# A change to a kernel

A Trainium2 kernel in Tile. Each change is traced through the code before it is run; then its result is given, and at the end why.

## The inputs

From the reference program:

~~~python
D_MODEL = 1024
BATCH = 1
SEQ = 256
DEPTH = 1
CHUNK = 64
Q_BLOCK = 128
SB_HEADS = 8
SB_HEAD_DIM = 64
SB_WIDTH = SB_HEADS * SB_HEAD_DIM
RW_HEADS = 8
RW_HEAD_DIM = 64
RW_WIDTH = RW_HEADS * RW_HEAD_DIM
W_LORA = 64
A_LORA = 64
G_LORA = 128
GN_EPS = RW_HEAD_DIM * 1e-5
N_BRANCH = 2
SB_COLS = 3 * SB_WIDTH
RW_COLS = 3 * RW_WIDTH + W_LORA + A_LORA + G_LORA
GATE_COLS = N_BRANCH * D_MODEL
IN_COLS = SB_COLS + RW_COLS + GATE_COLS
D_FF = ((8 * D_MODEL + 3 * 256 - 1) // (3 * 256)) * 256
RMS_EPS = 1e-6
MEM_LEN = 256
ATT_WIDTH = D_MODEL // 2
HEAD_DIM = 64
N_ATT_HEADS = ATT_WIDTH // HEAD_DIM
CONV_WIDTH = D_MODEL - ATT_WIDTH
CONV_K = 3
DILATED_PATTERNS = ((128, 1), (512, 4), (2048, 16))
N_MEM_HEADS = 4
MEM_HEAD_DIM = D_MODEL // N_MEM_HEADS
D_FF_2 = 4 * D_MODEL
NORM_EPS = 1e-6
NEG_INF = -1e30
IN_COLS_2 = 3 * ATT_WIDTH + 3 * CONV_WIDTH
_drawn_inputs = setup_inputs
def setup_inputs(seed=0):
    out = dict(first_inputs(seed))
    for name, value in second_inputs(seed + 1).items():
        if name != "x":
            out[name + "_2"] = value
    return out
def setup_inputs(seed=0):
    import zlib
    import numpy as np
    out = dict(_drawn_inputs(seed))
    spreads = {}
    factors = {'lnx_b': 4.558,
     'g_mix_2': 6.088,
     'g_attn_out_2': 8.0,
     'g_conv_out_2': 8.0,
     'g_xattn_2': 8.0,
     'g_mem_2': 8.0,
     'g_mlp_2': 7.439,
     'g_final_2': 2.725}
    for name, (base, spread) in spreads.items():
        noise = np.random.default_rng([zlib.crc32(name.encode()), seed]).standard_normal(out[name].shape)
        drawn = base * np.exp(spread * noise) if base else spread * noise
        out[name] = __import__('jax').numpy.asarray(drawn.astype(out[name].dtype))
    for name, factor in factors.items():
        out[name] = (out[name] * factor).astype(out[name].dtype)
    return out
~~~

## The kernel

This version passes the check below. Parts that the changes do not touch are left out, as marked.

~~~python
import math
from contextlib import ExitStack
import concourse.bass as bass
import concourse.tile as tile
from concourse import mybir
from concourse._compat import with_exitstack
F32 = mybir.dt.float32
F32R = mybir.dt.float32r
BF16 = mybir.dt.bfloat16
AF = mybir.ActivationFunctionType
ALU = mybir.AluOpType
AX = mybir.AxisListType
PSUM = bass.MemoryType.PSUM
DRAM = bass.MemoryType.DRAM
P = 128
T = 256
D = 1024
KC = D // P
KS = 4
FFN_FIRST = [("w_ffn_gate", 0), ("w_ffn_up", 0), ("w_ffn_gate", 1), ("w_ffn_up", 1)]
SW = KS * 256
AHEAD = 3
T2 = 4
HD = 64
NH = 8
NP = NH // 2
CH = 64
FF = 2816
NEG = -1e30
EPS = 1e-6
GN_EPS = HD * 1e-5
VECS = [
    ("norm_mix_pre", 8), ("b_gate", 16), ("mu_rw", 14), ("a0", 4), ("k_k", 4), ("k_a", 4),
    ("r_k", 4), ("lnx_w", 4), ("lnx_b", 4), ("norm_mix_post", 8), ("norm_ffn_pre", 8),
    ("norm_ffn_post", 8), ("g_mix_2", 8), ("conv_w_2", 12), ("g_attn_out_2", 4),
    ("g_conv_out_2", 4), ("g_xattn_2", 8), ("g_mem_2", 8), ("g_mlp_2", 8), ("g_final_2", 8),
]
VOFF = {}
_o = 0
for _n, _c in VECS:
    VOFF[_n] = _o
    _o += _c
NVEC = _o
CONSTS = [
# ... lines 45 to 48 left out
COFF = {}
# ... lines 50 to 53 left out
NCST = _o
NRES = COFF["eyeT"][0]
WEIGHTS = {
    "w_rw": (1024, 1792), "w_sb": (1024, 1536), "w_gate": (1024, 2048), "w_sb_out": (512, 1024),
    "w_rw_out": (512, 1024), "w_o": (1024, 1024), "w_ffn_gate": (1024, FF),
    "w_ffn_up": (1024, FF), "w_ffn_down": (FF, 1024), "w_in_2": (1024, 3072),
    "w_out_2": (1024, 1024), "w_q_mem_2": (1024, 1024), "w_kv_mem_2": (1024, 2048),
    "w_o_mem_2": (1024, 1024), "w_up_2": (1024, 4096), "w_down_2": (4096, 1024),
}
def slabs(rows, cols):
    out, off = [], 0
    for c in range(0, cols, 256):
        for k in range(0, rows // P, KS):
            m = min(KS, rows // P - k)
            out.append((off, k, m, c))
            off += P * m * 256
    return out
def blocks(name):
    return -(-(WEIGHTS[name][0] // P) // KS)
class Net:
    def __init__(self, ctx, tc, io, dbg=None):
        self.tc, self.nc, self.io = tc, tc.nc, io
        self.dbg = dbg
        self.last_table = None
        self.queue, self.ready = [], []
        nc = self.nc
        pool = lambda name, bufs=1, **k: ctx.enter_context(tc.tile_pool(name=name, bufs=bufs, **k))
        self.keep = pool("keep")
        self.pr = pool("wraw", 3)
        self.ph = pool("whi", 4)
        self.pl = pool("wlo", 4)
        self.cst = self.keep.tile([P, NRES], F32, name="cst")
        self.vec = self.keep.tile([P, NVEC], F32, name="vec")
        self.xh = self.keep.tile([P, KC, T], F32R, name="xh")
        self.xl = self.keep.tile([P, KC, T], F32R, name="xl")
        self.zh = self.keep.tile([P, NP, T], F32R, name="zh")
        self.zl = self.keep.tile([P, NP, T], F32R, name="zl")
    def psum(self, ctx, **bufs):
        for k, b in bufs.items():
            p = ctx.enter_context(self.tc.tile_pool(name=f"{k}{b}", bufs=b, space=PSUM, reuse_waits="tile"))
            setattr(self, "p" + k, p)
    def c(self, name):
        o, n = COFF[name]
        return self.cst[:, o:o + n]
    def load_c(self, pool, name):
        o, w = COFF[name]
        t = pool.tile([P, w], F32, name=name)
        self.nc.scalar.dma_start(t, self.io["cst"][:, o:o + w])
        return t
    def v(self, name, i):
        o = VOFF[name] + i
        return self.vec[:, o:o + 1]
    def dump(self, name, ap):
        if self.dbg is not None:
            self.dbg(self, name, ap)
    def _chain(self, ins):
        if self.last_table is not None:
            self.tc.add_manual_dep(
                ins.ins, self.last_table.name,
                mybir.DependencyInfo(mybir.DependencyClass.NoSync, mybir.DependencyReason.DATA),
                reason="table order")
        self.last_table = ins.ins
    def table(self, name):
        self._chain(self.nc.scalar.preload_act_table_set(name))
    def act(self, out, in_, func, **k):
        self._chain(self.nc.scalar.activation(out, in_, func, **k))
    def plan(self, *items):
        for name, groups in items:
            self.queue += [(name, g * blocks(name) + b) for g in groups for b in range(blocks(name))]
    def plan_together(self, *groups, then=()):
        for b in range(blocks(groups[0][0])):
            if b == 1:
                self.plan(*then)
            self.queue += [(name, g * blocks(name) + b) for name, g in groups]
    def fetch(self, ahead):
        while self.queue and len(self.ready) < ahead:
            name, i = self.queue.pop(0)
            self.ready.append((name, i, self.slab(name, i)))
    def slab(self, name, i):
# ... lines 133 to 135 left out
        raw = self.pr.tile([P, SW], F32, tag="wraw", name="wraw")
        hi = self.ph.tile([P, SW], F32R, tag="whi", name="whi")
        lo = self.pl.tile([P, SW], F32R, tag="wlo", name="wlo")
# ... lines 139 to 144 left out
    def group(self, name, g, xh, xl, tok=False, ps=None):
        ps = self.bank() if ps is None else ps
        for b in range(blocks(name)):
            self.block(ps, name, g, b, xh, xl, tok)
        return ps
    def together(self, groups, xh, xl, between=None):
        banks = [self.bank() for _ in groups]
        for b in range(blocks(groups[0][0])):
            if b == 1 and between is not None:
                between()
            for ps, (name, g) in zip(banks, groups):
                self.block(ps, name, g, b, xh, xl, False)
        return banks
    def bank(self):
        return self.pmm.tile([P, 2, T], F32, tag="mm", name="mm")
    def block(self, ps, name, g, b, xh, xl, tok):
        per = blocks(name)
        self.fetch(AHEAD)
        which, i, (hi, lo, k0, m) = self.ready.pop(0)
        if isinstance(xh, list):
# ... lines 165 to 169 left out
                for t, (w, a) in enumerate(((hi, xh), (hi, xl), (lo, xh))):
                    first = b == 0 and c == 0 and k == 0 and t == 0
                    last = b == per - 1 and c == 1 and k == m - 1 and t == 2
                    if tok:
                        lhsT, rhs = a[:, k0 + k, cc], w[:, k, :]
                    else:
                        lhsT, rhs = w[:, k, cc], a[:, k0 + k, :]
                    self.nc.tensor.matmul(ps[:, c, :], lhsT, rhs, start=first, stop=last,
                                          skip_group_check=True)
    def ax(self, name):
        return self.pax.tile([P, 512], F32, tag="ax", name=name)
    def sx(self, name):
        return self.psx.tile([P, 512], F32, tag="sx", name=name)
    def mm(self, out, lhsT, rhs, start=True, stop=True):
        self.nc.tensor.matmul(out, lhsT, rhs, start=start, stop=stop, skip_group_check=True)
    def split(self, src, hi, lo):
        self.nc.scalar.copy(hi, src)
        self.nc.vector.tensor_sub(lo, src, hi.bitcast(F32))
    def rstd(self, pool, src, width, tag):
        return self.rstd_sum(pool, [self.squares(pool, src)], width, tag)
    def sumsq(self, pool, s, acc):
        sq = pool.tile([P, 2, T], F32, tag="t2", name="sq", bufs=T2)
        self.nc.scalar.activation(sq, s, AF.Square)
        if acc is None:
            return sq
        a2 = pool.tile([P, 2, T], F32, tag="t2", name="sqa", bufs=T2)
        self.nc.vector.tensor_add(a2, acc, sq)
        return a2
    def rstd_sum(self, pool, parts, width, tag, square=None):
        ps = self.ax("ssum")
        for i, p in enumerate(parts):
            self.mm(ps[:, :T], self.ones, p, start=i == 0)
        lg = pool.tile([P, T], F32, tag="t1", name="lg", bufs=1)
        r = pool.tile([P, T], F32, tag=tag, name=tag)
        self.act(lg, ps[:, :T], AF.Ln, bias=self.eps, scale=1.0 / width)
        self.act(r, lg, AF.Exp, scale=-0.5)
        if square is not None:
            self.act(square, lg, AF.Exp, scale=-1.0)
        return r
    def rstd_tok(self, pool, acc, width):
        pr = self.ax("rtok")
        for t in range(2):
            self.mm(pr[:, t:t + 1], acc[:, t * P:(t + 1) * P], self.ones[:, 0:1], start=t == 0)
        rt = pool.tile([P, 2], F32, name="rt")
        self.act(rt, pr[:, 0:2], AF.Ln, bias=self.eps, scale=1.0 / width)
        self.act(rt, rt, AF.Exp, scale=-0.5)
        return rt
    def scaled(self, src, gname, hi, lo, first=0):
        for i, s in enumerate(src, first):
            for j in range(2):
                k, g = 2 * i + j, self.v(gname, 2 * i + j)
                self.nc.scalar.activation(hi[:, k, :], s[:, j, :], AF.Copy, scale=g)
                self.nc.vector.scalar_tensor_tensor(lo[:, k, :], s[:, j, :], g, hi[:, k, :].bitcast(F32),
                                                    op0=ALU.mult, op1=ALU.subtract)
    def squares(self, pool, src):
        acc = None
        for s in src:
            acc = self.sumsq(pool, s, acc)
        return self.folded(acc)
    def halves(self, pool, s):
        sq = self.sumsq(pool, s, None)
        return [sq[:, 0, :], sq[:, 1, :]]
    def folded(self, acc):
        self.nc.vector.tensor_add(acc[:, 0, :], acc[:, 0, :], acc[:, 1, :])
        return acc[:, 0, :]
    def normed(self, pool, src, r, gname, hi, lo):
        for i, s in enumerate(src):
            h = pool.tile([P, 2, T], F32, tag="t2", name="nh", bufs=T2)
            for j in range(2):
                self.nc.vector.scalar_tensor_tensor(
                    h[:, j, :], s[:, j, :], self.v(gname, 2 * i + j), r, op0=ALU.mult, op1=ALU.mult)
            self.split(h, hi[:, 2 * i:2 * i + 2, :], lo[:, 2 * i:2 * i + 2, :])
def pair(t):
    return t.rearrange("p (o t) -> p o t", o=1).to_broadcast([P, 2, T])
def pairs(t):
    return [t[:, i:i + 2, :] for i in range(0, t.shape[1], 2)]
@with_exitstack
def network(ctx, tc, io, out, dbg=None):
    nc = tc.nc
    n = Net(ctx, tc, io, dbg)
    keep = n.keep
    eps = keep.tile([P, 4], F32, name="eps")
    nc.vector.memset(eps[:, 0:1], EPS)
    nc.vector.memset(eps[:, 1:2], 1.0)
    nc.vector.memset(eps[:, 2:3], GN_EPS)
    nc.vector.memset(eps[:, 3:4], 10.0 * math.log(2.0))
    n.ones = keep.tile([P, P], F32, name="ones")
    nc.vector.memset(n.ones, 1.0)
    n.eps, n.one, n.gneps, n.kkb = (eps[:, i:i + 1] for i in range(4))
    four = lambda name: [(name, g) for g in range(4)]
    n.plan(("w_rw", range(7)), ("w_sb", range(6)), ("w_gate", range(4)), ("w_sb_out", range(4)),
           ("w_gate", range(4, 6)), ("w_rw_out", [0]), ("w_gate", [6]), ("w_rw_out", [1]),
           ("w_gate", [7]), ("w_rw_out", [2, 3]))
    n.plan_together(*four("w_o"))
    n.plan(("w_kv_mem_2", range(2)))
    n.plan_together(*FFN_FIRST)
    for g in range(2, FF // 256):
        n.plan(("w_ffn_gate", [g]), ("w_ffn_up", [g]))
    n.plan(("w_ffn_down", range(4)), ("w_kv_mem_2", range(2, 4)))
    n.plan_together(*four("w_in_2"))
    n.plan(("w_in_2", range(4, 12)))
    n.plan_together(*four("w_out_2"), then=[("w_kv_mem_2", [4])])
    n.plan_together(*four("w_q_mem_2"))
    n.plan(("w_kv_mem_2", range(5, 8)))
    n.plan_together(*four("w_o_mem_2"))
    n.plan_together(*four("w_up_2"))
    n.plan(("w_up_2", range(4, 16)), ("w_down_2", range(4)))
    first(n)
    tmp = ctx.enter_context(tc.tile_pool(name="tmp", bufs=1, reuse_waits="tile"))
    n.psum(ctx, mm=4, ax=4)
    res = ctx.enter_context(tc.tile_pool(name="res", bufs=1, reuse_waits="tile"))
    n.x = res.tile([P, KC, T], F32, name="x")
    nc.scalar.dma_start(n.x.rearrange("p c t -> p (c t)"), io["x"])
    with ExitStack() as mid:
        mem = mid.enter_context(tc.tile_pool(name="mem", bufs=1, reuse_waits="tile"))
        kT = mem.tile([P, KC, T], F32, name="kT")
        vm = mem.tile([P, 2, D], F32, name="vm")
        kv = memory(n, mem, tmp, kT, vm)
        branch_add(n, tmp, mem, "w_o", [n.zh, n.xh], [n.zl, n.xl], "norm_mix_post", lambda: kv(0),
                   "norm_ffn_pre", True)
        n.dump("x1", n.x.rearrange("p j c -> p (j c)"))
        kv(1)
        ffn(n, tmp, lambda: kv(2))
        kv(3)
        hybrid(n, tmp, kv)
        cross(n, tmp, kT, vm, kv)
    mlp(n, tmp, out)
def first(n):
    nc, tc = n.nc, n.tc
    with ExitStack() as ctx:
        tmp = ctx.enter_context(tc.tile_pool(name="tmp1", bufs=1))
        n.psum(ctx, mm=2, ax=3)
        sb = ExitStack()
        n.psum(sb, sx=3)
        one = ctx.enter_context(tc.tile_pool(name="one", bufs=1))
        s4 = ctx.enter_context(tc.tile_pool(name="s4", bufs=14))
        dr = ctx.enter_context(tc.tile_pool(name="dr", bufs=1, space=DRAM))
        def S(name, *shape):
            return s4.tile([P, *(shape or (NP, T))], F32, tag="s4", name=name)
        def B(name, *shape):
            return b4.tile([P, *(shape or (NP, T))], F32, tag="b4", name=name)
        xin = [S("x0"), S("x1")]
        for i in range(4):
            nc.sync.dma_start(xin[i // 2][:, 2 * (i % 2):2 * (i % 2) + 2, :].rearrange("p c t -> p (c t)"),
                              n.io["x"][:, i * 512:(i + 1) * 512])
        nc.scalar.dma_start(n.vec, n.io["vec"])
        n.table("natural_log_exp_and_others")
        xp = pairs(xin[0]) + pairs(xin[1])
        start = ExitStack()
        xg = start.enter_context(tc.tile_pool(name="xg", bufs=1))
        gh = xg.tile([P, KC, T], F32R, name="gh")
        gl = xg.tile([P, KC, T], F32R, name="gl")
        n.scaled(xp, "norm_mix_pre", gh, gl)
        r = n.rstd(tmp, xp, D, "rs")
        n.fetch(AHEAD)
        nc.sync.dma_start(n.cst, n.io["cst"][:, :NRES])
        lg = S("lg", 2, 512)
        lora, gup = lg[:, 0, :], lg[:, 1, :]
        nc.sync.dma_start(lora, n.io["lora"])
        nc.sync.dma_start(gup, n.io["g_up"])
        wx = S("wx", 2, 512)
        w0b = wx[:, 0, :]
        nc.sync.dma_start(w0b, n.io["w0"].rearrange("(o f) -> o f", o=1).to_broadcast([P, 512]))
        xs = wx[:, 1, :].rearrange("p (c t) -> p c t", c=2)
        omu = one.tile([P, 14], F32, name="omu")
        o = VOFF["mu_rw"]
        nc.vector.tensor_scalar(omu, n.vec[:, o:o + 14], -1.0, 1.0, op0=ALU.mult, op1=ALU.add)
        pad = [one.tile([P, 2, T + 1], F32, name=f"pad{i}") for i in range(2)]
        for t in pad:
            nc.vector.memset(t[:, :, 0:1], 0.0)
        def shifted(g, dst, d0, scale=None):
            if scale is None:
                ps = n.group("w_rw", g, n.xh, n.xl)
            else:
                ps = n.group("w_rw", g, gh, gl)
            t = pad[g % 2]
            for c in range(2):
                a, b = omu[:, 2 * g + c:2 * g + c + 1], n.v("mu_rw", 2 * g + c)
                if scale is None:
                    nc.scalar.activation(dst[:, d0 + c, :], ps[:, c, :], AF.Copy, scale=a)
                    nc.scalar.activation(t[:, c, 1:], ps[:, c, :], AF.Copy, scale=b)
                else:
                    nc.vector.scalar_tensor_tensor(dst[:, d0 + c, :], ps[:, c, :], a, scale,
                                                   op0=ALU.mult, op1=ALU.mult)
                    nc.vector.scalar_tensor_tensor(t[:, c, 1:], ps[:, c, :], b, scale,
                                                   op0=ALU.mult, op1=ALU.mult)
            nc.vector.tensor_add(dst[:, d0:d0 + 2, :], dst[:, d0:d0 + 2, :], t[:, :, 0:T])
        shifted(0, xs, 0, r)
        kf = S("k")
        shifted(1, kf, 0, r)
        n.normed(tmp, xp, r, "norm_mix_pre", n.xh, n.xl)
        shifted(2, kf, 2, r)
        start.close()
        b4 = ctx.enter_context(tc.tile_pool(name="b4", bufs=7))
        n.table("sigmoid_and_others")
        n.act(xs[0:64, 0, :], xs[0:64, 0, :], AF.Tanh)
        sg = S("sg", 2, 512)
        for h in range(2):
            ps = n.ax("wraw")
            n.mm(ps, xs[0:64, 0, h * P:(h + 1) * P], lora[0:64, :])
            wr = tmp.tile([P, 512], F32, tag="c2", name="wr", bufs=3)
            nc.vector.tensor_add(wr, ps, w0b)
            n.act(sg[:, h, :], wr, AF.Sigmoid)
        aT = S("a")
        for i in range(2):
            ps = n.ax("apre")
            for c in range(2):
                j = 2 * i + c
                n.mm(ps[:, c * T:(c + 1) * T], lora[64:128, j * P:(j + 1) * P], xs[64:128, 0, :],
                     start=c == 0)
                n.act(aT[:, j, :], ps[:, c * T:(c + 1) * T], AF.Sigmoid, bias=n.v("a0", j))
        n.act(xs[:, 1, :], xs[:, 1, :], AF.Sigmoid)
        gT = S("g")
        for i in range(2):
            ps = n.ax("gpre")
# ... lines 385 to 390 left out
        EP = s4.tile([P, 4 * NP, CH + 1], F32, tag="rv", name="EP", bufs=3)
        nc.vector.memset(EP[:, :, 0:1], 1.0)
        EN = S("EN")
# ... lines 394 to 408 left out
        DP = one.tile([P, 2, NP, CH], F32, name="DP")
# ... lines 410 to 416 left out
        for i in range(2):
            ps = n.ax("kss")
            ksq = tmp.tile([P, 2, T], F32, tag="c2", name="ksq", bufs=3)
            nc.scalar.activation(ksq, kk[:, 2 * i:2 * i + 2, :], AF.Square)
            n.mm(ps, n.c("blk"), ksq)
            cl = tmp.tile([P, 2, T], F32, tag="c2", name="cl", bufs=3)
# ... lines 423 to 426 left out
        AR = [S(f"AR{h}", NP, 2, P) for h in range(2)]
# ... lines 428 to 444 left out
        RX = [S(f"R{h}", NP, 2, P) for h in range(2)]
        BK = [S(f"BK{h}", NP, 2, P) for h in range(2)]
# ... lines 447 to 459 left out
        rT, vT = (s4.tile([P, NP, T], F32, tag="rv", name=k, bufs=3) for k in "rv")
# ... lines 461 to 488 left out
        park = dr.tile([2, P, NP * T], F32, name="park")
# ... lines 490 to 492 left out
        M = [S(f"M{h}", NH, P) for h in range(2)]
        G = [S(f"G{h}", NH, P) for h in range(2)]
        Y0 = S("Y0")
        scrM = dr.tile([2, NH, 4, 32, 32], F32, name="scrM")
        for h in range(2):
            for j in range(NP):
                psn = n.ax("nv")
                for r_ in range(2):
# ... lines 501 to 507 left out
                    nh = tmp.tile([P, 2, P], F32, tag="c1", name="nhm", bufs=3)
                    nc.vector.tensor_mul(nh.rearrange("p a s -> p (a s)"), ps[:, T:], n.c("wmask"))
                    vs = Vt[:, h, j, rr]
                    n.mm(psn[:, rr], nh[:, 0, :], vs, start=r_ == 0)
                    n.mm(psn[rr, P:2 * P], vs, nh[:, 1, :], start=False)
                nc.scalar.copy(RX[h][:, j, 1, :], psn[:, 0:P])
                nc.scalar.copy(Y0[:, j, h * P:(h + 1) * P], psn[:, P:2 * P])
        qs, ks, vs_ = B("qs"), B("ks"), B("vs", 2, 512)
        for g in range(2):
            ps = n.group("w_sb", g, n.xh, n.xl)
            nc.scalar.activation(qs[:, 2 * g:2 * g + 2, :], ps, AF.Copy, scale=HD ** -0.5)
        for g in range(2):
            ps = n.group("w_sb", 2 + g, n.xh, n.xl)
            nc.scalar.copy(ks[:, 2 * g:2 * g + 2, :], ps)
        for g in range(2):
            ps = n.group("w_sb", 4 + g, n.xh, n.xl, tok=True)
            nc.vector.tensor_copy(vs_[:, :, g * 256:(g + 1) * 256], ps)
        for b in range(4):
# ... lines 526 to 528 left out
        Q = S("Q", 32, 32)
# ... lines 530 to 533 left out
        Ti = one.tile([P, 16, 32], F32, name="Ti")
        o, w = COFF["eyeT"]
        nc.scalar.dma_start(Ti.rearrange("p c t -> p (c t)"), n.io["cst"][:, o:o + w])
        for t in range(1, 32):
            pr = tmp.tile([P, 16, 32], F32, tag="c2", name="pr", bufs=3)
# ... lines 539 to 541 left out
        scrT = dr.tile([2, NH, 4, 32, 32], F32, name="scrT")
# ... lines 543 to 545 left out
        TT = [S(f"TT{h}", NH, P) for h in range(2)]
# ... lines 547 to 553 left out
        sbf = tmp.tile([P, 384], F32, tag="t15", name="sbf", bufs=4)
        o, w = COFF["sbmask"]
        nc.scalar.dma_start(sbf, n.io["cst"][:, o:o + w])
        sbm = one.tile([P, 384], BF16, name="sbm")
        nc.scalar.copy(sbm, sbf)
        idb = one.tile([P, P], BF16, name="idb")
        nc.scalar.copy(idb, n.c("ident"))
        sh = b4.tile([P, NP, T], F32R, tag="b4", name="sh")
        sl = b4.tile([P, NP, T], F32R, tag="b4", name="sl")
        for j in range(NP):
            po = n.sx("po")
            for r_ in range(2):
# ... lines 566 to 570 left out
                zm = tmp.tile([P, 384], F32, tag="t15", name="zm", bufs=4)
                ab = tmp.tile([P, 384], F32, tag="t15", name="ab", bufs=4)
# ... lines 573 to 577 left out
                n.mm(pz[:, P:T], n.c("negones"), zm[:, T:384], start=False)
                wt = ab
                n.act(wt, pz[:, :384], AF.Exp)
                hc = slice((2 * j + r_) * 64, (2 * j + r_) * 64 + 64)
                n.mm(po[rr, 0:T], vs_[:, 0, hc], wt[:, 0:T])
                n.mm(po[rr, P:T], vs_[:, 1, hc], wt[:, T:384], start=False)
            of = tmp.tile([P, T], F32, tag="sb1", name="of", bufs=1)
            nc.vector.tensor_copy(of, po[:, :T])
            n.dump(f"o_sb{j}", of)
            n.split(of, sh[:, j, :], sl[:, j, :])
        SA = [s4.tile([P, 2, NP, P], F32, tag="rv", name=f"SA{i}", bufs=3) for i in range(3)]
        Sd = [SA[i][:, 0] for i in range(3)]
# ... lines 590 to 592 left out
        def solve(h):
            X = RX[h]
            for q in range(2):
# ... lines 596 to 601 left out
                x0 = tmp.tile([P, 4, P], F32, tag="c2", name="x0", bufs=3)
# ... lines 603 to 606 left out
                y1 = tmp.tile([P, 4, P], F32, tag="c2", name="y1", bufs=3)
# ... lines 608 to 652 left out
        def outputs(h):
            cs = [c for c in (2 * h, 2 * h + 1) if c > 0]
            ps = n.ax("ys")
            w = len(cs) * CH
            tt = slice(cs[0] * CH, (h + 1) * P)
            for j in range(NP):
                for i, c in enumerate(cs):
                    n.mm(ps[:, j * w + i * CH:j * w + (i + 1) * CH], Sd[c - 1][:, j, :],
                         AR[h][:, j, 1, (c % 2) * CH:(c % 2 + 1) * CH], start=j == 0 and i == 0)
            nc.vector.tensor_add(Y0[:, :, tt], ps[:, :NP * w].rearrange("p (j s) -> p j s", j=NP),
                                 Y0[:, :, tt])
        X0 = solve(0)
        s1 = state(0, X0, None)
        s2 = state(1, X0, s1)
        outputs(0)
        X1 = solve(1)
        state(2, X1, s2)
        outputs(1)
        n.dump("Y", Y0.rearrange("p j c -> p (j c)"))
        gr = [None] * 4
        def gate(g):
            i, h = g // 2, 2 * (g % 2)
            if h == 0:
                gr[i] = B(f"gate{i}")
            ps = n.group("w_gate", g, n.xh, n.xl)
            nc.scalar.copy(gr[i][:, h:h + 2, :], ps)
        def sig(g):
            i, h = g // 2, 2 * (g % 2)
            for c in (h, h + 1):
                n.act(gr[i][:, c, :], gr[i][:, c, :], AF.Sigmoid, bias=n.v("b_gate", NP * i + c))
        for g in range(4):
            gate(g)
        n.table("sigmoid_and_others")
        for g in range(4):
            sig(g)
        sb.close()
        n.psum(ctx, mm=3)
        for g in range(4):
            ps = n.group("w_sb_out", g, sh, sl)
            o = gr[g // 2][:, 2 * (g % 2):2 * (g % 2) + 2, :]
            nc.vector.tensor_mul(o, ps, o)
        n.table("natural_log_exp_and_others")
        yc, gw, gb = S("yc"), S("gw"), S("gb")
        nc.sync.dma_start(flat(gw), park[0])
        nc.sync.dma_start(flat(gb), park[1])
        oh = s4.tile([P, NP, T], F32R, tag="rv", name="oh", bufs=3)
        ol = s4.tile([P, NP, T], F32R, tag="rv", name="ol", bufs=3)
        for i in range(2):
            ii = slice(2 * i, 2 * i + 2)
            ps = n.ax("mean")
            n.mm(ps, n.c("blk"), Y0[:, ii, :])
            yi = yc[:, ii, :]
            nc.vector.scalar_tensor_tensor(yi, ps.rearrange("p (c t) -> p c t", c=2), -1.0 / HD,
                                           Y0[:, ii, :], op0=ALU.mult, op1=ALU.add)
            sq = tmp.tile([P, 2, T], F32, tag="c2", name="ysq", bufs=3)
            nc.scalar.activation(sq, yi, AF.Square)
            pv = n.ax("var")
            n.mm(pv, n.c("blk"), sq)
            lv = tmp.tile([P, 2, T], F32, tag="c2", name="lgv", bufs=3)
            n.act(lv, pv.rearrange("p (c t) -> p c t", c=2), AF.Ln, bias=n.gneps, scale=1.0 / HD)
            n.act(lv, lv, AF.Exp, scale=-0.5)
            nc.vector.tensor_mul(yi, yi, lv)
            nc.vector.tensor_mul(yi, yi, gw[:, ii, :])
            nc.vector.tensor_add(yi, yi, gb[:, ii, :])
            n.split(yi, oh[:, ii, :], ol[:, ii, :])
        n.dump("o_rw", yc.rearrange("p j c -> p (j c)"))
        def merge(g):
            ps = n.group("w_rw_out", g, oh, ol)
            gg = slice(2 * (g % 2), 2 * (g % 2) + 2)
            t = tmp.tile([P, 2, T], F32, tag="t2", name="mt", bufs=T2)
            nc.vector.tensor_mul(t, ps, gr[2 + g // 2][:, gg, :])
            nc.vector.tensor_add(t, t, gr[g // 2][:, gg, :])
            hi, lo = (n.zh, n.zl) if g < 2 else (n.xh, n.xl)
            n.split(t, hi[:, 2 * g:2 * g + 2, :], lo[:, 2 * g:2 * g + 2, :])
        n.table("sigmoid_and_others")
        for g in (4, 5, 6, 7):
            gate(g)
            sig(g)
            if g > 4:
                merge(g - 5)
        merge(3)
        n.table("natural_log_exp_and_others")
def branch_add(n, tmp, pool, w, hi, lo, gname, filler, after, side=False):
    nc = n.nc
    f = pool.tile([P, KC, T], F32, tag="f", name="f")
    acc = None
    banks = n.together([(w, g) for g in range(4)], hi, lo) if side else None
    for g in range(4):
        ps = banks[g] if side else n.group(w, g, hi, lo)
        if g < 3:
            acc = n.sumsq(tmp, ps, acc)
        else:
            parts = [n.folded(acc)] + n.halves(tmp, ps)
        for c in range(2):
            nc.scalar.activation(f[:, 2 * g + c, :], ps[:, c, :], AF.Copy, scale=n.v(gname, 2 * g + c))
    r = pair(n.rstd_sum(tmp, parts, D, "rs"))
    filler()
    for i, (a, b) in enumerate(zip(pairs(f), pairs(n.x))):
        nc.vector.tensor_mul(a, a, r)
        nc.vector.tensor_add(b, b, a)
        n.scaled([b], after, n.xh, n.xl, i)
def plain_add(n, w, hi, lo, between=None):
    for g, ps in enumerate(n.together([(w, g) for g in range(4)], hi, lo, between)):
        n.nc.vector.tensor_add(n.x[:, 2 * g:2 * g + 2, :], ps, n.x[:, 2 * g:2 * g + 2, :])
def ffn(n, tmp, filler):
    nc, tc = n.nc, n.tc
    with tc.tile_pool(name="ffn", bufs=1, reuse_waits="tile") as pool:
        rs = []
        banks = n.together(FFN_FIRST, n.xh, n.xl, lambda: rs.append(
            pair(n.rstd_sum(tmp, [n.squares(tmp, pairs(n.x))], D, "rs"))))
        r = rs[0]
        n.table("silu_and_others")
        fh = pool.tile([P, FF // P, T], F32R, name="fh")
        fl = pool.tile([P, FF // P, T], F32R, name="fl")
        for g in range(FF // 256):
            pg = banks[2 * g] if g < 2 else n.group("w_ffn_gate", g, n.xh, n.xl)
            s = tmp.tile([P, 2, T], F32, tag="t2", name="s", bufs=T2)
            nc.vector.tensor_mul(s, pg, r)
            n.act(s, s, AF.Silu)
            pu = banks[2 * g + 1] if g < 2 else n.group("w_ffn_up", g, n.xh, n.xl)
            m = tmp.tile([P, 2, T], F32, tag="t2", name="m", bufs=T2)
            nc.vector.tensor_mul(m, pu, r)
            nc.vector.tensor_mul(m, m, s)
            n.split(m, fh[:, 2 * g:2 * g + 2, :], fl[:, 2 * g:2 * g + 2, :])
        n.table("natural_log_exp_and_others")
        branch_add(n, tmp, pool, "w_ffn_down", fh, fl, "norm_ffn_post", filler, "g_mix_2")
    n.dump("x2", n.x.rearrange("p j c -> p (j c)"))
def memory(n, mem, tmp, kT, vm):
    nc = n.nc
    m = mem.tile([P, KC, T], F32, tag="f", name="mraw")
    nc.scalar.dma_start(m.rearrange("p c t -> p (c t)"), n.io["mem"])
    mh = mem.tile([P, KC, T], F32R, name="memh")
    ml = mem.tile([P, KC, T], F32R, name="meml")
    r = n.rstd(tmp, pairs(m), D, "rs")
    n.normed(tmp, pairs(m), r, "g_mem_2", mh, ml)
    def kv(g, ps=None):
        ps = n.group("w_kv_mem_2", g, mh, ml, tok=g >= 4, ps=ps)
        if g < 4:
            nc.scalar.copy(kT[:, 2 * g:2 * g + 2, :], ps)
        else:
            nc.scalar.copy(vm[:, :, (g - 4) * 256:(g - 3) * 256], ps)
    return kv
def hybrid(n, tmp, kv):
    nc, tc = n.nc, n.tc
    with ExitStack() as ctx:
        pool = ctx.enter_context(tc.tile_pool(name="hyb", bufs=1, reuse_waits="tile"))
        r2 = pool.tile([P, T], F32, name="r2")
        rs = []
        def norms():
            acc = n.squares(tmp, pairs(n.x))
            rs.append(pair(n.rstd_sum(pool, [acc], D, "rm", r2)))
            rs.append(n.rstd_tok(pool, acc, D))
        banks = n.together([("w_in_2", g) for g in range(4)], n.xh, n.xl, norms)
        r, rt = rs
        q = pool.tile([P, NP, T], F32, name="q2")
        k = pool.tile([P, NP, T], F32, name="k2")
        v = pool.tile([P, 2, 512], F32, name="v2")
# ... lines 810 to 819 left out
        at = pool.tile([P, NP, T], F32, name="at")
        dil = n.load_c(pool, "dil").rearrange("p (h s) -> p h s", h=2)
        for j in range(NP):
            po = n.ax("po")
            for r_ in range(2):
# ... lines 825 to 828 left out
                sc = tmp.tile([P, 384], F32, tag="t15", name="sc", bufs=5)
                st = tmp.tile([P, 8], F32, tag="st", name="st", bufs=4)
                w = tmp.tile([P, 384], F32, tag="t15", name="w", bufs=5)
# ... lines 832 to 845 left out
                wt = tmp.tile([P, 384], F32, tag="t15", name="wt2", bufs=5)
                nc.scalar.copy(wt, pt[:, :384])
                hc = slice((2 * j + r_) * 64, (2 * j + r_) * 64 + 64)
                n.mm(po[rr, 0:T], v[:, 0, hc], wt[:, 0:T])
                n.mm(po[rr, P:T], v[:, 1, hc], wt[:, T:384], start=False)
            nc.vector.tensor_copy(at[:, j, :], po[:, :T])
        n.dump("attn", at.rearrange("p j c -> p (j c)"))
        yh = pool.tile([P, KC, T], F32R, name="yh")
        yl = pool.tile([P, KC, T], F32R, name="yl")
        ra = n.rstd(tmp, pairs(at), 512, "ra")
        n.normed(tmp, pairs(at), ra, "g_attn_out_2", yh, yl)
        bg = pool.tile([P, NP, T], F32, name="bg")
        cg = pool.tile([P, NP, T], F32, name="cg")
        u = pool.tile([P, NP, T + 2], F32, name="u")
        cv = pool.tile([P, NP, T], F32, name="cv")
# ... lines 861 to 879 left out
        def conv_norm():
            rc = n.rstd(tmp, pairs(cv), 512, "rs")
            kv(4, n.ax("kv").rearrange("p (c t) -> p c t", c=2))
            n.normed(tmp, pairs(cv), rc, "g_conv_out_2", yh[:, NP:, :], yl[:, NP:, :])
        plain_add(n, "w_out_2", yh, yl, conv_norm)
    n.dump("x3", n.x.rearrange("p j c -> p (j c)"))
def cross(n, tmp, kT, vm, kv):
    nc, tc = n.nc, n.tc
    with ExitStack() as ctx:
        pool = ctx.enter_context(tc.tile_pool(name="xat", bufs=1, reuse_waits="tile"))
        n.scaled(pairs(n.x), "g_xattn_2", n.xh, n.xl)
        rs = []
        banks = n.together([("w_q_mem_2", h) for h in range(4)], n.xh, n.xl, lambda: rs.append(
            n.rstd_tok(pool, n.squares(tmp, pairs(n.x)), D)))
        rt, = rs
        rn = pool.tile([P, 2], F32, name="rn")
        nc.vector.tensor_scalar(rn, rt, -1.0, None, op0=ALU.mult)
        oh = pool.tile([P, KC, T], F32R, name="xoh")
        ol = pool.tile([P, KC, T], F32R, name="xol")
        for h in range(4):
            q = pool.tile([P, 2, T], F32, tag="xq", name="xq", bufs=4)
            nc.scalar.activation(q, banks[h], AF.Copy, scale=-1.0 / 16.0)
            if h:
                kv(4 + h)
            pz = n.ax("pz")
            for t in range(2):
                for c in range(2):
                    n.mm(pz[:, t * T:(t + 1) * T], q[:, c, t * P:(t + 1) * P], kT[:, 2 * h + c, :],
                         start=t == 0 and c == 0)
            st = tmp.tile([P, 8], F32, tag="st", name="st", bufs=4)
            w = tmp.tile([P, 2, T], F32, tag="t2", name="w", bufs=T2)
            nc.vector.tensor_reduce(st[:, 0:2], pz.rearrange("p (t s) -> p t s", t=2), axis=AX.X,
                                    op=ALU.min)
            nc.vector.tensor_mul(st[:, 0:2], st[:, 0:2], rt)
            for t in range(2):
                n.act(w[:, t, :], pz[:, t * T:(t + 1) * T], AF.Exp, scale=rn[:, t:t + 1],
                      bias=st[:, t:t + 1],
                      accum_out=st[:, 2 + t:3 + t])
            nc.vector.reciprocal(st[:, 4:6], st[:, 2:4])
            for t in range(2):
                nc.vector.tensor_scalar(w[:, t, :], w[:, t, :], st[:, 4 + t:5 + t], None,
                                        op0=ALU.mult)
            pt = n.ax("pt")
            for s in range(2):
                for t in range(2):
                    nc.tensor.transpose(pt[:, s * T + t * P:s * T + (t + 1) * P],
                                        w[:, t, s * P:(s + 1) * P], n.c("ident"))
            wt = tmp.tile([P, 2, T], F32, tag="t2", name="wt", bufs=T2)
            nc.scalar.copy(wt.rearrange("p s t -> p (s t)"), pt)
            po = n.ax("po")
            for c in range(2):
                for s in range(2):
                    n.mm(po[:, c * T:(c + 1) * T], vm[:, s, h * 256 + c * P:h * 256 + (c + 1) * P],
                         wt[:, s, :], start=c == 0 and s == 0)
            of = tmp.tile([P, 2, T], F32, tag="t2", name="of", bufs=T2)
            nc.vector.tensor_copy(of.rearrange("p c t -> p (c t)"), po)
            n.split(of, oh[:, 2 * h:2 * h + 2, :], ol[:, 2 * h:2 * h + 2, :])
        plain_add(n, "w_o_mem_2", oh, ol)
    n.dump("x4", n.x.rearrange("p j c -> p (j c)"))
def mlp(n, tmp, out):
    nc, tc = n.nc, n.tc
    with ExitStack() as ctx:
        pool = ctx.enter_context(tc.tile_pool(name="mlp", bufs=1, reuse_waits="tile"))
        n.scaled(pairs(n.x), "g_mlp_2", n.xh, n.xl)
        r2 = pool.tile([P, T], F32, name="r2")
        def norm():
            ps = n.ax("ssum")
            n.mm(ps[:, :T], n.ones, n.squares(tmp, pairs(n.x)))
            lg = tmp.tile([P, T], F32, tag="t1", name="lg", bufs=1)
            n.act(lg, ps[:, :T], AF.Ln, bias=n.eps, scale=1.0 / D)
            n.act(r2, lg, AF.Exp, scale=-1.0)
        banks = n.together([("w_up_2", g) for g in range(4)], n.xh, n.xl, norm)
        ah = pool.tile([P, 32, T], F32R, name="ah")
        al = pool.tile([P, 32, T], F32R, name="al")
        for g in range(16):
            ps = banks[g] if g < 4 else n.group("w_up_2", g, n.xh, n.xl)
            a = tmp.tile([P, 2, T], F32, tag="t2", name="a", bufs=T2)
            nc.scalar.activation(a, ps, AF.Relu)
            m = tmp.tile([P, 2, T], F32, tag="t2", name="m", bufs=T2)
            nc.vector.scalar_tensor_tensor(m, ps, 0.0, a, op0=ALU.max, op1=ALU.mult)
            n.split(m, ah[:, 2 * g:2 * g + 2, :], al[:, 2 * g:2 * g + 2, :])
        r2 = pair(r2)
        y = pool.tile([P, KC, T], F32, name="y")
        acc = None
        for g in range(4):
            gg = slice(2 * g, 2 * g + 2)
            ps = n.group("w_down_2", g, ah, al)
            t = tmp.tile([P, 2, T], F32, tag="t2", name="dn", bufs=T2)
            nc.vector.tensor_mul(t, ps, r2)
            nc.vector.tensor_add(t, t, n.x[:, gg, :])
            if g < 3:
                acc = n.sumsq(tmp, t, acc)
            else:
                parts = [n.folded(acc)] + n.halves(tmp, t)
            for c in range(2):
                nc.scalar.activation(y[:, 2 * g + c, :], t[:, c, :], AF.Copy,
                                     scale=n.v("g_final_2", 2 * g + c))
        r = pair(n.rstd_sum(tmp, parts, D, "rs"))
        o = out.rearrange("(c p) t -> p c t", p=P)
        for i in range(0, KC, 2):
            nc.vector.tensor_mul(y[:, i:i + 2, :], y[:, i:i + 2, :], r)
            (nc.sync if i % 4 else nc.scalar).dma_start(o[:, i:i + 2, :], y[:, i:i + 2, :])
def constants():
    import numpy as np
    i = np.arange(P)
    f = np.float32
    c = {}
    c["ident"] = np.eye(P, dtype=f)
    same = i[:, None] // 64 == i[None, :] // 64
# ... lines 989 to 1002 left out
    c["eye64"] = np.tile(np.eye(64, dtype=f), (2, 1))
# ... lines 1004 to 1009 left out
def arrays_of(inputs):
# ... lines 1011 to 1027 left out
    mats = {
        "w_sb": w[:, :1536], "w_rw": order(w[:, 1536:3328]), "w_gate": w[:, 3328:],
    }
    for k in WEIGHTS:
# ... lines 1032 to 1040 left out
def kernel(**inputs):
# ... lines 1042 to 1046 left out
    for name, a in arrays_of(inputs).items():
        arrays[f"in_{name}"] = a
        io[name] = nc.dram_tensor(f"in_{name}", a.shape, mybir.dt.from_np(a.dtype), kind="ExternalInput").ap()
    out = nc.dram_tensor("out_0", (D, T), F32, kind="ExternalOutput").ap()
# ... lines 1051 to 1055 left out
~~~

## The check

Each version is built for the chip and then run in the instruction-level simulator with its race detector on. The run must end, and the outputs must be finite and agree with the reference within bounds. A version can fail by a data race, a semaphore race, a deadlock, NaN or inf, wrong values, a read of memory that it has not written, or a refusal by the build. The simulator fills memory that was never written with NaN and refuses most reads of bytes that still belong to an earlier tile. Tile gives a tile its slot at its first write; tiles of one tag take their slots in the order in which the code first writes them, while other ready work may be reordered; a deadlock over slots is found when the kernel is built.

## Change 1, to the kernel above

~~~diff
--- before.py
+++ after.py
@@ -257,8 +257,8 @@
     nc.vector.memset(n.ones, 1.0)
     n.eps, n.one, n.gneps, n.kkb = (eps[:, i:i + 1] for i in range(4))
     four = lambda name: [(name, g) for g in range(4)]
-    n.plan(("w_rw", range(7)), ("w_sb", range(6)), ("w_gate", range(4)), ("w_sb_out", range(4)),
-           ("w_gate", range(4, 6)), ("w_rw_out", [0]), ("w_gate", [6]), ("w_rw_out", [1]),
+    n.plan(("w_rw", range(7)), ("w_sb", range(6)), ("w_gate", range(6)), ("w_sb_out", range(4)),
+           ("w_rw_out", [0]), ("w_gate", [6]), ("w_rw_out", [1]),
            ("w_gate", [7]), ("w_rw_out", [2, 3]))
     n.plan_together(*four("w_o"))
     n.plan(("w_kv_mem_2", range(2)))
@@ -312,6 +312,8 @@
         for i in range(4):
             nc.sync.dma_start(xin[i // 2][:, 2 * (i % 2):2 * (i % 2) + 2, :].rearrange("p c t -> p (c t)"),
                               n.io["x"][:, i * 512:(i + 1) * 512])
+            if i == 1:
+                n.fetch(1)
         nc.scalar.dma_start(n.vec, n.io["vec"])
         n.table("natural_log_exp_and_others")
         xp = pairs(xin[0]) + pairs(xin[1])
@@ -360,7 +362,7 @@
         n.normed(tmp, xp, r, "norm_mix_pre", n.xh, n.xl)
         shifted(2, kf, 2, r)
         start.close()
-        b4 = ctx.enter_context(tc.tile_pool(name="b4", bufs=7))
+        b4 = ctx.enter_context(tc.tile_pool(name="b4", bufs=8))
         n.table("sigmoid_and_others")
         n.act(xs[0:64, 0, :], xs[0:64, 0, :], AF.Tanh)
         sg = S("sg", 2, 512)
@@ -680,10 +682,10 @@
             i, h = g // 2, 2 * (g % 2)
             for c in (h, h + 1):
                 n.act(gr[i][:, c, :], gr[i][:, c, :], AF.Sigmoid, bias=n.v("b_gate", NP * i + c))
-        for g in range(4):
+        for g in range(6):
             gate(g)
         n.table("sigmoid_and_others")
-        for g in range(4):
+        for g in range(6):
             sig(g)
         sb.close()
         n.psum(ctx, mm=3)
@@ -719,17 +721,17 @@
         def merge(g):
             ps = n.group("w_rw_out", g, oh, ol)
             gg = slice(2 * (g % 2), 2 * (g % 2) + 2)
-            t = tmp.tile([P, 2, T], F32, tag="t2", name="mt", bufs=T2)
+            t = tmp.tile([P, 2, T], F32, tag="t2", name="mt", bufs=3)
             nc.vector.tensor_mul(t, ps, gr[2 + g // 2][:, gg, :])
             nc.vector.tensor_add(t, t, gr[g // 2][:, gg, :])
             hi, lo = (n.zh, n.zl) if g < 2 else (n.xh, n.xl)
             n.split(t, hi[:, 2 * g:2 * g + 2, :], lo[:, 2 * g:2 * g + 2, :])
         n.table("sigmoid_and_others")
-        for g in (4, 5, 6, 7):
+        merge(0)
+        for g in (6, 7):
             gate(g)
             sig(g)
-            if g > 4:
-                merge(g - 5)
+            merge(g - 5)
         merge(3)
         n.table("natural_log_exp_and_others")
 def branch_add(n, tmp, pool, w, hi, lo, gname, filler, after, side=False):
~~~

### Trace

1. The hunks, in order.
   - Plan: `w_gate` groups 4 and 5 move ahead of `w_sb_out`.
   - `n.fetch(1)` runs after the second `x` DMA, touching `wraw`, `whi` and `wlo`.
   - `b4` grows from 7 to 8 buffers of 4096 bytes per partition.
   - The gate and sigmoid loops run to 6, touching `gr[2]` and the `mm` banks.
   - `mt` takes `bufs=3` instead of `T2` on tag `t2` of pool `tmp1`.
   - The last loop becomes `merge(0)`, then gates 6 and 7, each followed by a merge, then `merge(3)`.

2. Does the consumption order match the plan? `block` pops `self.ready.pop(0)` with no search.
   - The plan gives gates 0 to 5, `w_sb_out` 0 to 3, `w_rw_out` 0, gate 6, `w_rw_out` 1, gate 7, `w_rw_out` 2 and 3.
   - The code runs `for g in range(6): gate(g)`, four `w_sb_out` groups, `merge(0)`, `gate(6)`, `merge(1)`, `gate(7)`, `merge(2)`, `merge(3)`.
   - Block counts are 2 for `w_gate` (8 row chunks over KS=4) and 1 for `w_sb_out` and `w_rw_out`. `plan` and `group` both use `blocks(name)`, so the sequences are equal entry by entry.

3. Does the early fetch break a slot count or read something unset? At that point `ready` is empty, so one slab of `w_rw` group 0 is taken, and the later `n.fetch(AHEAD)` adds two. That makes three `wraw` tiles of 3 and three `whi`/`wlo` of 4. The first `block` then fetches nothing, because `len(self.ready)` is already 3. The slab's engine lines are left out. Its arguments are weights, and the printed pools exist since `Net.__init__`. Only the placement in the DMA stream changes.

4. Are `gr[2]` and `gr[3]` written before being read? `gate(4)` has i=2, h=0 and creates `gr[2]`, writing columns 0:2. `gate(5)` has h=2 and writes 2:4. `sig(4)` and `sig(5)` read columns 0 to 3 with bias `b_gate` 8 to 11. `merge(0)` and `merge(1)` read `gr[2]`; `gate(6)` creates `gr[3]`, `gate(7)` fills its second half, and `merge(2)` and `merge(3)` follow. `merge(1)` after `gate(6)` needs only `gr[2][:, 2:4]` and `gr[0][:, 2:4]`, both complete.

5. Can `b4` deadlock? At `gate2` the live tiles are `sh`, `sl`, `gate0` and `gate1`. `qs`, `ks` and `vs` have had their last reads in the attention loop. `gate3` comes after `w_sb_out`, which is the last reader of `sh` and `sl`. Eight slots are ample; a wait points only at earlier work.

6. PSUM: gates 4 and 5 now use the two-bank `mm` pool, with 3 `ax` and 3 `sx` banks also open. That is 8 banks. `sb.close()` and `n.psum(ctx, mm=3)` stay where they were. Each gate bank is emptied by `nc.scalar.copy` before its slot comes round again, so no bank order changes.

7. Activation tables: `sig(4)` and `sig(5)` run after `n.table("sigmoid_and_others")` and before the natural-log table, chained by `_chain`. `merge(0)` uses vector operations and a scalar copy. The Trainium skill's ScalarE page says copy is a filler function in every set, so any active table serves it.

8. `xh` and `xl` are overwritten in `merge(2)`. `gate(7)` is the last reader and precedes it in code; Tile's tracking orders the write after the read.

9. Space: does the extra 4096 bytes fit? The Trainium skill's SBUF page gives about 208 KiB usable. The printed tiles in bytes:
   - `keep` without `cst`: 584 + 16384 + 8192 + 16 + 512 = 25688.
   - Weights: 11 × 4096 = 45056, running total 70744.
   - `s4`: 14 × 4096 = 57344, total 128088; `rv`: 3 × 4160 = 12480, total 140568.
   - `b4`: 8 × 4096 = 32768, total 173336.
   - `tmp1`: `t2` 8192, `t1` 1024, `rs` 1024, `c2` 6144, `c1` 3072, `t15` 6144, `sb1` 1024, total 199960.
   - `one`: `omu` 56, pads 4112, `DP` 2048, `Ti` 2048, `sbm` 768, `idb` 256, total 209248.

10. That leaves about 3,600 bytes for `cst` and for any hidden tile or tag. Named resident candidates are `ident` 512, `blk` 512, `negones` 512, `wmask` 1024 and `eye64` 256, or 2816 together if all stand before `eyeT`. So about 800 bytes remain for the other constants. The decay running sum and the stick-breaking running sum each plausibly need a 128-column matrix of 512 bytes, which would take 1024. The list is left out, so the total cannot be closed; before the change 4096 more bytes were free.

11. Does `mt` with `bufs=3` give space back? Tag `t2` of `tmp1` is first used by `sumsq` and `normed` with `bufs=T2`, which is 4. One tag shares its slots, so a 3 on a later request beside a 4 either leaves four slots, is refused as inconsistent, or sets three and frees 2048 bytes. No printed line settles which. If slots become three, `merge` needs one `mt` per call and `normed` one `nh`, while the `sumsq` chain holds at most `acc`, `sq` and `sqa`, three tiles. No deadlock follows.

12. Weighing: order, slots, banks and values all close. The riskiest new access is `merge(0)` reading `gr[2]`, closed by `for g in range(6): sig(g)`. What stays open is the build: a `b4` enlarged by 4 KiB against about 3,600 bytes left for constants, and a tag requested with two different buffer counts. Either would stop the build before any run. The forecast leans to a refusal by the build, with a pass almost as likely because the deciding constant list is unseen.

Verdict before the run: the build refuses it (chance of passing: 46 in 100).

### Result

The version was refused by the build.

~~~text
AssertionError: In a pool, same tags must have the same bufs, align_bytes and offset, but bufs 3 != 4 or align_bytes 32 != 32 or offset None != None for t2
  line 1054, in kernel: network(tc, io, out)
  line 277, in network: first(n)
  line 730, in first: merge(0)
  line 724, in merge: t = tmp.tile([P, 2, T], F32, tag="t2", name="mt", bufs=3)
~~~

## Trying a fix

Step 11 named this outcome: `mt`, first requested in `merge(0)`, brings the message's 3 from `bufs=3`; the 4 is `T2` from `sumsq` and `normed` on tag `t2`. A repair must request one count. `T2` suits, since `mlp` holds four `t2` tiles through shared `sumsq`.

~~~diff
--- before.py
+++ after.py
@@ -722,5 +722,5 @@
             ps = n.group("w_rw_out", g, oh, ol)
             gg = slice(2 * (g % 2), 2 * (g % 2) + 2)
-            t = tmp.tile([P, 2, T], F32, tag="t2", name="mt", bufs=3)
+            t = tmp.tile([P, 2, T], F32, tag="t2", name="mt", bufs=T2)
             nc.vector.tensor_mul(t, ps, gr[2 + g // 2][:, gg, :])
             nc.vector.tensor_add(t, t, gr[g // 2][:, gg, :])
~~~

With `bufs=T2` every printed request for `t2` in `tmp1` names 4, so the assertion is met. Gate order, the early fetch and the eighth `b4` buffer stay. The main risk is space: step 9 counted 209248 bytes with four `t2` slots, leaving about 3,600 for `cst` and unseen tiles, and the assertion may have hidden an overflow. A pass is somewhat likelier than a refusal over space. Chance of passing: 64 in 100.

The patched version was refused by the build.

~~~text
ValueError: Not enough space for pool "b4" with 32 kb per partition, max_allocated=0 in MemoryType.SB. There was 31.65625 kb per partition left
  Pool allocated at kernel.py:365
  line 1054, in kernel: network(tc, io, out)
~~~

### A second try, on top of the first

The first fault is gone: `b4` is refused at line 365 because 32 kb is asked and 31.65625 kb is left. The first patch exposed this overflow, which the tag assertion had hidden. `bufs=8` asks for 8 × 4096 = 32768 bytes, and 32416 remain, so 352 bytes are missing; seven buffers would have fitted. The change's eighth buffer set it off. A repair that keeps all eight buffers must free at least 352 bytes beside `b4`. In `tmp1`, tags `t1` and `sb1` each hold one [P, T] float32 tile of 1024 bytes. Tile `lg` on `t1` is last read by the `AF.Exp` call in `rstd`, before `of` is first written in the stick-breaking loop. Putting `of` on `t1`, also with `bufs=1`, removes `sb1` and leaves all eight `b4` buffers.

~~~diff
--- before.py
+++ after.py
@@ -584,5 +584,5 @@
                 n.mm(po[rr, 0:T], vs_[:, 0, hc], wt[:, 0:T])
                 n.mm(po[rr, P:T], vs_[:, 1, hc], wt[:, T:384], start=False)
-            of = tmp.tile([P, T], F32, tag="sb1", name="of", bufs=1)
+            of = tmp.tile([P, T], F32, tag="t1", name="of", bufs=1)
             nc.vector.tensor_copy(of, po[:, :T])
             n.dump(f"o_sb{j}", of)
~~~

Dropping `sb1` frees 1024 bytes against 352 missing, so `b4` should fit with 672 to spare. Both users of `t1` have the same shape, dtype and `bufs=1`, and `lg` is dead before `of` is written, so no deadlock arises. A left-out line using `sb1` would keep its space, which looks unlikely. The moved gates and merges, not yet run, remain a smaller risk. Chance of passing: 85 in 100.

The patched version passed the check.

The two refusals show that the tag request and the space total both had to be mended, and the pass shows that mending these two is enough; the patched version was not run on a chip. The two patches together cure both faults for the check and keep all eight `b4` buffers and the moved gates. They give up a separate slot for `of`, which now follows `lg`, last read by the `AF.Exp` call that stands in `rstd_sum`, which `rstd` calls. That no left-out line uses `sb1` was a guess, marked as such, and the build that now fits agrees with it.

## Why change 1 failed

Within one pool, all requests of a tag have to agree in `bufs`, `align_bytes` and `offset`; the first message states this rule, and here only `bufs` differed, 3 against 4. Before the change `mt` also asked for `bufs=T2`, so the printed requests matched.

The second fault has its own rule: a pool has to fit, slots times slot size summed over its tags, in what the other open pools leave per partition. With `b4` at seven buffers that sum had closed.

On a chip. The build refuses this version, so no program exists and nothing reaches a chip.

On a chip. The build refuses this version, so no program exists and nothing reaches a chip.

The trace in hindsight. Step 11 holds the first fault as one of three outcomes; the first message picks the refusal, so its other two fall away. Steps 9 and 10 hold the second, which only the first try's run showed. With step 9's usable size and total, the shortage reported there puts `cst`, padding and any hidden tile at about 3,900 bytes together, so the lean of step 10 was right although its list of constants was partly a guess.

Three sentences go too far. Step 3 ends with only the DMA placement changing, yet `slab` also takes `whi` and `wlo` tiles, and the left-out lines after those requests move earlier with it. Step 6 ends with no bank order changing, yet gates 4 and 5 move from the `mm=3` pool to the `mm=2` pool, without harm. Step 12 sets the 4 KiB of `b4` against about 3,600 bytes that already count the eighth buffer. The patched version passed with the order of steps 2 and 4 and the early fetch unchanged.

To carry over. When a change edits the `bufs` of one tile request, find every other request of the same tag in the same pool, including those in helpers such as `sumsq` and `normed`, and check that all ask for the same count. When it enlarges a pool, add up the space with that count, since the first refusal can hide an overflow.
